# A change to a kernel

A Trainium2 kernel in raw Bass. Each change is traced through the code before it is run; then its result is given, and at the end why.

## The inputs

From the reference program:

~~~python
D_MODEL = 1024
BATCH = 1
SEQ = 512
DEPTH = 1
D_MIX = D_MODEL
A_HEADS = 8
A_HEAD_DIM = 64
A_WIDTH = A_HEADS * A_HEAD_DIM
IDX_HEADS = 8
IDX_DIM = 32
TOPK_MAX = 256
B_HEADS = 8
B_NOPE_DIM = 64
B_ROPE_DIM = 32
B_V_DIM = 64
B_WIDTH = B_HEADS * B_V_DIM
Q_LORA = 256
KV_LORA = 128
ROPE_THETA = 10000.0
Q_BLOCK = 128
DEEPNORM_ALPHA = (2 * DEPTH) ** 0.25
DEEPNORM_BETA = (8 * DEPTH) ** -0.25
LN_EPS = 1e-5
RMS_EPS = 1e-6
IN_SPLITS = (A_WIDTH, A_WIDTH, A_WIDTH, A_WIDTH, IDX_HEADS * IDX_DIM, IDX_DIM, IDX_HEADS,
             Q_LORA, KV_LORA, B_ROPE_DIM, B_WIDTH)
D_IN = sum(IN_SPLITS)
kernel_name = "hymba_dsa_mla_deepnorm_layer"
_drawn_inputs = setup_inputs
def setup_inputs(seed: int = 0) -> dict:
    key = jax.random.key(seed)
    ks = jax.random.split(key, 10)
    x = jax.random.normal(ks[0], (BATCH, SEQ, D_MODEL), jnp.float32)
    positions = jnp.broadcast_to(jnp.arange(SEQ, dtype=jnp.int32), (BATCH, SEQ))
    col_scale = jnp.concatenate([
        jnp.ones((2 * A_WIDTH,), jnp.float32),
        jnp.full((A_WIDTH,), DEEPNORM_BETA, jnp.float32),
        jnp.ones((D_IN - 3 * A_WIDTH,), jnp.float32)])
    w_in = jax.random.normal(ks[1], (DEPTH, D_MODEL, D_IN), jnp.float32) * (D_MODEL ** -0.5) * col_scale
    q_norm_g = 1.0 + 0.01 * jax.random.normal(ks[2], (DEPTH, Q_LORA), jnp.float32)
    w_uq = jax.random.normal(ks[3], (DEPTH, Q_LORA, B_HEADS * (B_NOPE_DIM + B_ROPE_DIM)), jnp.float32) * (Q_LORA ** -0.5)
    kv_norm_g = 1.0 + 0.01 * jax.random.normal(ks[4], (DEPTH, KV_LORA), jnp.float32)
    ukv_scale = jnp.concatenate([jnp.ones((B_NOPE_DIM,), jnp.float32),
                                 jnp.full((B_V_DIM,), DEEPNORM_BETA, jnp.float32)])
    w_ukv = (jax.random.normal(ks[5], (DEPTH, KV_LORA, B_HEADS, B_NOPE_DIM + B_V_DIM), jnp.float32)
             * (KV_LORA ** -0.5) * ukv_scale).reshape(DEPTH, KV_LORA, B_HEADS * (B_NOPE_DIM + B_V_DIM))
    w_out = jax.random.normal(ks[6], (DEPTH, D_MIX, D_MODEL), jnp.float32) * (D_MIX ** -0.5) * DEEPNORM_BETA
    ln_g = 1.0 + 0.01 * jax.random.normal(ks[7], (DEPTH, D_MODEL), jnp.float32)
    ln_b = 0.01 * jax.random.normal(ks[8], (DEPTH, D_MODEL), jnp.float32)
    return {"x": x, "positions": positions, "w_in": w_in, "q_norm_g": q_norm_g,
            "w_uq": w_uq, "kv_norm_g": kv_norm_g, "w_ukv": w_ukv, "w_out": w_out,
            "ln_g": ln_g, "ln_b": ln_b}
def setup_inputs(seed=0):
    import zlib
    import numpy as np
    out = dict(_drawn_inputs(seed))
    spreads = {}
    factors = {'q_norm_g': 8.0, 'w_uq': 3.33, 'kv_norm_g': 8.0, 'ln_g': 5.73, 'ln_b': 5.982}
    for name, (base, spread) in spreads.items():
        noise = np.random.default_rng([zlib.crc32(name.encode()), seed]).standard_normal(out[name].shape)
        drawn = base * np.exp(spread * noise) if base else spread * noise
        out[name] = __import__('jax').numpy.asarray(drawn.astype(out[name].dtype))
    for name, factor in factors.items():
        out[name] = (out[name] * factor).astype(out[name].dtype)
    return out
~~~

## The kernel

This version passes the check below. Parts that the changes do not touch are left out, as marked.

~~~python
import numpy as np
import concourse.bass as bass
from concourse import mybir
from contextlib import ExitStack
P = 128
SEQ, D_MODEL = 512, 1024
TT = SEQ // P
KT = D_MODEL // P
A_HEADS, A_DIM = 8, 64
A_WIDTH = A_HEADS * A_DIM
IDX_HEADS, IDX_DIM = 8, 32
TOP_K = min(256, SEQ // 4)
B_HEADS, NOPE, ROPE_D, V_DIM = 8, 64, 32, 64
B_QK = NOPE + ROPE_D
Q_LORA, KV_LORA = 256, 128
QL_T = Q_LORA // P
ALPHA = 2 ** 0.25
LN_EPS, RMS_EPS = 1e-5, 1e-6
BANK = 512
FREQ_A, FREQ_B = A_DIM // 2, ROPE_D // 2
NFREQ = FREQ_A + FREQ_B
NEG = -3.0e38
TAKEN = -3.3e38
def build(nc, x, xT, positions, freqs, w_in, q_norm_g, w_uq, kv_norm_g, w_ukv, w_out, ln_g, ln_b, out):
    f32, f32r, i32 = mybir.dt.float32, mybir.dt.float32r, mybir.dt.int32
    ACT, ALU = mybir.ActivationFunctionType, mybir.AluOpType
    c0 = 4 * A_WIDTH
    N_IDX = IDX_HEADS * IDX_DIM + IDX_DIM + IDX_HEADS
    N_LAT = Q_LORA + KV_LORA + ROPE_D
    GROUPS = [(c0, N_IDX), (c0 + N_IDX, N_LAT), (0, BANK), (A_WIDTH, BANK), (2 * A_WIDTH, BANK),
              (3 * A_WIDTH, BANK), (c0 + N_IDX + N_LAT, BANK)]
    G_IDX, G_LAT, G_Q, G_K, G_V, G_GA, G_GB = range(7)
    NG = len(GROUPS)
# ... lines 34 to 37 left out
    LOADS = [(w_in_v[:, 2 * q:2 * q + 2, c:c + n], n) for c, n in GROUPS for q in range(KT // 2)]
    C_UQN = 2 * len(LOADS)
    LOADS.append((w_uq_v[:, :, 0:B_HEADS * NOPE], B_HEADS * NOPE))
    C_UQP = 2 * len(LOADS)
    LOADS.append((w_uq_v[:, :, B_HEADS * NOPE:B_HEADS * B_QK], B_HEADS * ROPE_D))
    C_UKN = 2 * len(LOADS)
    C_UKV = C_UKN + 1
    LOADS.append((w_ukv_v, BANK))
    C_OUT = 2 * len(LOADS)
    LOADS += [(w_out_v[:, k], BANK) for k in range(KT)]
    NCHUNK = 2 * len(LOADS)
    RING = 8
    RPAIR = RING // 2
    def width(c):
        return LOADS[c // 2][1]
    ORDER = [3, 2, 1, 0]
    HEADS = A_HEADS
    NU_A = TT * HEADS
    NU = 2 * NU_A
    NPASS = 2 * TT
    NPAIR = TT * B_HEADS // 2
    def unit(u):
        v, h = divmod(u, HEADS)
        m = ORDER[v % TT]
        return v, m, h, (m + 1) * P
    O_AFTER = [NU_A + HEADS * (i + 1) + OT_AT - T_LAG for i in range(TT - 1)] + [NU]
# ... lines 64 to 71 left out
    OUT_AT = [NU_A + HEADS * (i + 1) + OT_AT + 2 for i in range(TT)]
    PIECES = [[slice(0, BANK), slice(BANK, D_MODEL)]] * (TT - 1) + [[slice(0, BANK), slice(BANK, BANK + BANK // 2),
                                                                    slice(BANK + BANK // 2, D_MODEL)]]
    slot_of = {x: n for n, x in enumerate(slots)}
    VB_ORDER = [3, 0, 1, 2]
    PAIR_AT = {NU_A + 2 * g + 2 + PV_LAG: g for g in range(NPAIR) if NU_A + 2 * g + 2 + PV_LAG < NU}
    PAIRS_LATE = NPAIR - len(PAIR_AT)
    base = -(-nc.sbuf_base // 64) * 64
    def sb(name, kib, shape, dt=f32):
        return nc.alloc_sbuf_tensor_at(name, shape, dt, offset=base + int(kib * 1024))
# ... lines 82 to 99 left out
    o_norm = sb("o_norm", 92, [P, A_WIDTH])
    obT = sb("obT", 92, [P, B_HEADS // 2, P])
    tmp = sb("tmp", 94, [P, 2, BANK])
    y = sb("y", 94, [P, D_MODEL])
# ... lines 104 to 113 left out
    q_tmp = sb("q_tmp", 130, [P, 2, BANK])
    vb = sb("vb", 130, [P, TT, B_HEADS * V_DIM])
    idx_tok = sb("idx_tok", 138, [P, TT, N_IDX])
    lat_tok = sb("lat_tok", 143, [P, TT, N_LAT])
# ... lines 118 to 122 left out
    probsT_b = sb("probsT_b", 162, [P, 3, 2, BANK], f32r)
    vb_parts = [sb(f"vb_parts{j}", kib, [P, B_HEADS // 2, 4, V_DIM], f32r) for j, kib in enumerate((174, 196, 130, 88))]
    probs = sb("probs", 16, [P, NPROBS, BANK])
    trig_tmp = sb("trig_tmp", 178, [P, 2, 2 * TT * NFREQ])
    probsT = sb("probsT", 26, [P, 3, BANK])
    causal = sb("causal", 194, [P, SEQ])
    score = sb("score", 196, [P, (2 + 3 + 4) * P])
    half_sum = sb("half_sum", 200, [P, 2, 2, P])
    trig = sb("trig", 200.5, [P, 2, TT, NFREQ])
    ident = sb("ident", 202, [P, P])
# ... lines 133 to 135 left out
    freq_sb = sb("freq_sb", 204.25, [P, NFREQ])
    crossed = sb("crossed", 204.5, [P, 2, P])
    def wo_lo(k, half):
        return (wo_lo_a if k < KT // 2 else wo_lo_b)[:, k % (KT // 2), half]
    def y_of(i):
        return y_last if i == TT - 1 else y
    SCORE_AT = {1: 0, 2: 2 * P, 3: 5 * P}
    at = 0
    def col(n):
        nonlocal at
        at += n
        return small[:, at - n:at]
# ... lines 148 to 154 left out
    with ExitStack() as ctx:
        ps = ctx.enter_context(nc.psum_tensor("ps", [P, 8, BANK], f32))
        acc, side = ps[:, 0:4], ps[:, 4:8]
        ps_o, ps_y, ps_s, ps_pT = ps[:, 0:2], ps[:, 2:4], ps[:, 4:6], ps[:, 6:8]
        def sem(name):
            return ctx.enter_context(nc.semaphore(name))
# ... lines 161 to 189 left out
        vb_hi_ready, vb_lo_dve, vb_lo_pool = sem("vb_hi_ready"), sem("vb_lo_dve"), sem("vb_lo_pool")
        pair_read, pair_crossed, pair_merged = sem("pair_read"), sem("pair_crossed"), sem("pair_merged")
        rinv_ready, gate_scaled, obT_ready = sem("rinv_ready"), sem("gate_scaled"), sem("obT_ready")
        o_ps_read, o_ready = sem("o_ps_read"), sem("o_ready")
        oT_hi_ready, oT_lo_ready = sem("oT_hi_ready"), sem("oT_lo_ready")
        out_ps_ready, out_ps_read, y_ready = sem("out_ps_ready"), sem("out_ps_read"), sem("y_ready")
        var_ready, rstd_ready = sem("var_ready"), sem("rstd_ready")
        dve_step = sem("dve_step")
        block = ctx.enter_context(nc.Block())
        F_IQ, F_IK = 0, 2 * (TT - 1)
        F_LOGIT = F_IK + 1
        F_LAT = F_LOGIT + (TT - 1) * IDX_HEADS
        F_QT = F_LAT + QL_T + 1
        F_KT = F_QT + A_HEADS // 2
        F_END = F_KT + A_HEADS // 2
        A_QPE = NG * TT
        A_QN = A_QPE + TT
        A_KN = A_QN + 4
        A_VB = A_KN + 4
        A_END = A_VB + TT
        A_QPET, A_KPET = A_END + 2, A_END + 6
        def seen(n):
            return 2 * (n // 4)
        def last_seen(fills, bank):
            return seen([n for n in fills if n % 4 == bank][-1]) + 2
        ACC_LAST = [last_seen([*range(A_END), A_QPET, A_QPET + 1, A_KPET], b) for b in range(4)]
        SIDE_LAST = [last_seen(range(F_END), b) for b in range(4)]
        def wait_chunk_used(eng, c):
            g, k = divmod(c, KT)
            if k < KT - 1:
                eng.wait_ge(chunk_used, (KT - 1) * g + k + 1)
            else:
                eng.wait_ge(acc_ready, TT * (g + 1))
        def wait_tok(eng, g, m):
            eng.wait_ge(acc_read[m], 2 * (g + 1))
        def out_ps(i, b):
            bank = (ps_s[:, 0], ps_s[:, 1], ps_o[:, 0])[b] if i == TT - 1 else ps_y[:, b]
            return bank[:, 0:PIECES[i][b].stop - PIECES[i][b].start]
        def pair_done(g):
            return NU_A + 2 * (g + 1)
        def wait_wo_hi(eng, j):
            if j < RING:
                eng.wait_ge(wo_hi_ready, j + 1)
            else:
                eng.wait_ge(w_hi_ready, C_OUT + j - RING + 1)
        @block.sync
        def _(sp):
            def load(q):
                if q >= RPAIR:
                    sp.wait_ge(w_lo_ready, 2 * (q - RPAIR) + 2)
                src, n = LOADS[q]
                s = 2 * (q % RPAIR)
                sp.dma_start(w_raw[:, s:s + 2, 0:n], src).then_inc(w_loaded[q % RPAIR], 16)
            xT_v = xT.rearrange("(k p) t -> p k t", p=P)
            for q, (a, b) in enumerate(((0, 1), (1, 2), (2, 4), (4, 6), (6, 8))):
                sp.dma_start(x_raw[:, a:b, :], xT_v[:, a:b, :]).then_inc(x_loaded[q], 16)
                if q >= 2:
                    load(q - 1)
                if q == 2:
                    sp.dma_start(pos_i[:, :], positions).then_inc(pos_loaded, 16)
                    sp.dma_start(freq_sb[:, :], freqs).then_inc(pos_loaded, 16)
            sp.dma_start(gq, q_norm_g).then_inc(norm_g_loaded, 16)
            sp.dma_start(gkv, kv_norm_g).then_inc(norm_g_loaded, 16)
            for q in range(RPAIR, C_OUT // 2):
                load(q)
            for n in range(F_KT, F_END):
                sp.wait_ge(side_read[n % 4], seen(n) + 2)
                h = 2 * (n - F_KT)
                for a in range(2):
                    sp.dma_start(kaT_swap[A_DIM * a:A_DIM * (a + 1), h:h + 2, :].bitcast(f32),
                                 kaT[A_DIM * (1 - a):A_DIM * (2 - a), h:h + 2, :].bitcast(f32)).then_inc(kaT_swapped, 16)
            sp.wait_ge(acc_ready, A_END + 2)
            for q in range(C_OUT // 2, C_OUT // 2 + RPAIR):
                load(q)
            sp.wait_ge(acc_read[2], ACC_LAST[2])
            sp.dma_start(kbT[NOPE:B_QK, 1:B_HEADS, :],
# ... lines 266 to 283 left out
        def _(pool):
# ... lines 285 to 293 left out
            def rotate_queries(m):
# ... lines 295 to 307 left out
                pool.tensor_tensor(src[:, :, 0], t1[:, :, 0], t2[:, :, 0], ALU.subtract).then_inc(q_rotated, 1)
                pool.tensor_tensor(src[:, :, 1], t1[:, :, 1], t2[:, :, 1], ALU.add).then_inc(q_rotated, 1)
            for c in range(C_OUT):
                n, s = width(c), c % RING
# ... lines 312 to 320 left out
            for m in range(TT):
# ... lines 322 to 325 left out
                    pool.wait_ge(qpe_rotated, 2 * m)
                n = B_HEADS * ROPE_D
                src, t1, t2 = (v.rearrange("p (h a f) -> p h a f", a=2, f=FREQ_B)
                               for v in (qpe_tok[:, m, :], tmp[:, 0, 0:n], tmp[:, 1, 0:n]))
                cos, sin = (trig[:, j, m, FREQ_A:NFREQ].unsqueeze(1).broadcast_to([P, B_HEADS, FREQ_B]) for j in (1, 0))
                for a in range(2):
                    pool.tensor_tensor(t1[:, :, a], src[:, :, a], cos, ALU.mult).then_inc(q_step, 1)
                    pool.tensor_tensor(t2[:, :, a], src[:, :, 1 - a], sin, ALU.mult).then_inc(q_step, 1)
                pool.wait_ge(q_step, 4 * (TT + m + 1))
                pool.tensor_tensor(src[:, :, 0], t1[:, :, 0], t2[:, :, 0], ALU.subtract).then_inc(qpe_rotated, 1)
                pool.tensor_tensor(src[:, :, 1], t1[:, :, 1], t2[:, :, 1], ALU.add).then_inc(qpe_rotated, 1)
            for j in (3, 2):
                pool.wait_ge(vb_hi_ready, VB_ORDER.index(j) + 1)
                pool.tensor_tensor(vb_parts[j][:, :, 1:3], vb[:, j, :].rearrange("p (q a d) -> p q a d", a=2, d=V_DIM),
                                   vb_parts[j][:, :, 0:4:3], ALU.subtract).then_inc(vb_lo_pool, 1)
            def scale_gate(i):
                m = ORDER[i]
                pool.wait_ge(rinv_ready, i + 1)
                wait_tok(pool, G_GB, m)
                g3 = gate[:, m, A_WIDTH:].rearrange("p (h d) -> p h d", h=HEADS)
                pool.tensor_tensor(g3, g3, rinv.unsqueeze(2).broadcast_to([P, HEADS, V_DIM]), ALU.mult).then_inc(gate_scaled, 1)
            for j in range(2 * KT):
                c = C_OUT + j
                pool.wait_ge(w_loaded[(c // 2) % RPAIR], 16 * (c // 2 // RPAIR + 1))
                wait_wo_hi(pool, j)
                if j == 0:
                    pool.wait_ge(scores_ready, NU_A)
                pool.tensor_tensor(wo_lo(j // 2, j % 2), w_raw[:, c % RING, :], wo_hi[:, j // 2, j % 2],
                                   ALU.subtract).then_inc(w_lo_ready, 1)
                if j == SCALE_AT:
                    scale_gate(0)
            def root(i):
                pool.wait_ge(var_ready, i + 1)
                pool.tensor_tensor(rstd, aggr[:, 2:3], minus_half[:, 0:1], ALU.pow).then_inc(rstd_ready, 1)
            scale_gate(1)
            root(0)
            scale_gate(2)
            scale_gate(3)
            root(1)
            root(2)
            root(3)
        @block.scalar
        def _(act):
            act.dma_start(w_raw[:, 0:2, 0:N_IDX], LOADS[0][0]).then_inc(w_loaded[0], 16)
            def split_hi(c):
                n, s = width(c), c % RING
                act.wait_ge(w_loaded[(c // 2) % RPAIR], 16 * (c // 2 // RPAIR + 1))
                if c >= C_OUT:
                    k, half = divmod(c - C_OUT, 2)
                    dst = wo_hi[:, k, half]
                else:
                    dst = w_hi[:, s, 0:n]
                    if c >= RING:
                        wait_chunk_used(act, c - RING)
                act.activation(dst, w_raw[:, s, 0:n], ACT.Copy).then_inc(w_hi_ready, 1)
            def evac_group(g):
                dst = {G_IDX: idx_tok, G_LAT: lat_tok, G_Q: q_tok, G_K: k_tok, G_V: va}.get(g, gate)
                off = A_WIDTH if g == G_GB else 0
                n = GROUPS[g][1]
                if g == G_GA:
                    act.wait_ge(relu_used, (TT - 1) * IDX_HEADS)
                    act.wait_ge(kpe_rotated, TT)
                    act.wait_ge(side_ready, F_LAT + QL_T + 1)
                for m in range(TT):
                    act.wait_ge(acc_ready, TT * g + m + 1)
                    act.activation(dst[:, m, off:off + n], acc[:, m, 0:n],
                                   ACT.Silu if g in (G_GA, G_GB) else ACT.Copy).then_inc(acc_read[m], 2)
            for k in range(KT):
                act.wait_ge(x_loaded[k if k < 2 else 1 + k // 2], 16)
                act.activation(x_hi[:, k, :], x_raw[:, k, :], ACT.Copy).then_inc(x_hi_ready, 1)
                split_hi(k)
            def evac_idxT(n):
                act.wait_ge(side_ready, n + 1)
                if n < F_IK:
                    m, quad = divmod(n, 2)
                    dst = iqT[:, 4 * quad:4 * quad + 4, m * P:(m + 1) * P]
                else:
                    dst = ikT[:, :].rearrange("p (a b) -> p a b", a=4)
                act.activation(dst, side[:, n % 4].rearrange("p (a b) -> p a b", a=4), ACT.Copy).then_inc(side_read[n % 4], 2)
            def relu_unit(i):
                n, N = F_LOGIT + i, (2 + i // IDX_HEADS) * P
                act.wait_ge(side_ready, n + 1)
                if i >= 4:
                    act.wait_ge(relu_used, i - 3)
                act.activation(relu[:, i % 4, 0:N], side[:, n % 4, 0:N], ACT.Relu, scale=IDX_DIM ** -0.5).then_inc(side_read[n % 4], 2)
            def evac_lat_hi():
                act.wait_ge(norm_g_loaded, 32)
                for t in range(QL_T + 1):
                    n = F_LAT + t
                    act.wait_ge(side_ready, n + 1)
                    act.activation(latT_hi[:, t, :], side[:, n % 4], ACT.Copy,
                                   scale=gq[:, t:t + 1] if t < QL_T else gkv).then_inc(lat_hi_ready, 1)
            def high_parts(first, i):
                dst, n = (qaT if first == F_QT else kaT), first + i
                act.wait_ge(side_ready, n + 1)
                for a in range(2):
                    rows = slice(A_DIM * a, A_DIM * (a + 1))
                    act.activation(dst[rows, 2 * i + a, :], side[rows, n % 4], ACT.Copy).then_inc(a_hi_ready, 1)
            for g in range(NG):
                nxt = KT * (g + 1)
                for j in range(KT - 1):
                    if nxt + j < C_OUT and not (g == G_IDX and j == KT - 2):
                        split_hi(nxt + j)
                    if g == G_IDX and j == 2:
                        act.wait_ge(trig_arg_ready, 1)
                        act.activation(trig[:, :, :, :].rearrange("p a t f -> p (a t f)"), trig_tmp[:, 0, :],
                                       ACT.Sin).then_inc(trig_ready, 1)
                    if g == G_Q:
# ... lines 434 to 439 left out
                        else:
                            for i in range(4 * (j - 2), 4 * (j - 1)):
                                relu_unit(i)
                    if g == G_GA and j >= QT_AT:
                        high_parts(F_QT, j - QT_AT)
                    if g == G_GB and j >= KT_AT:
                        high_parts(F_KT, j - KT_AT)
                evac_group(g)
# ... lines 448 to 465 left out
            def evac_qpeT(j):
                quad, r = divmod(j, 2)
                act.wait_ge(acc_ready, A_END + quad + 1)
                ins = act.activation(qbT[NOPE:B_QK, 4 * quad + r, :], ps_y[32 * r:32 * r + 32, quad], ACT.Copy)
                if r == 1:
                    ins.then_inc(acc_read[2 + quad], 1)
            def exp_unit(u):
                N = unit(u)[3]
                act.wait_ge(masked_ready, u + 1)
                act.activation(probs[:, u % NPROBS, 0:N], probs[:, u % NPROBS, 0:N], ACT.Exp, bias=neg_max[:, u % 8:u % 8 + 1],
                               scale=-1.0, accum_out=row_sum[:, u:u + 1]).then_inc(probs_ready, 1)
# ... lines 477 to 486 left out
            def copy_probsT(u):
                N = unit(u)[3]
                act.wait_ge(transposed, slot_of[u] + 1)
                if u >= 3:
                    act.wait_ge(pv_done, u - 2)
                dst = probsT[:, u % 3, 0:N] if u < NU_A else probsT_b[:, u % 3, 0, 0:N]
                act.activation(dst, ps_pT[:, slot_of[u] % 2, 0:N], ACT.Copy).then_inc(probsT_copied, 1)
            def copy_oT_hi(i, b):
                n = slot_of[i, b]
                if i >= 2 and b == 0:
                    act.wait_ge(out_ps_ready, 2 * (i - 1))
                if b == 0:
                    act.wait_ge(transposed, n + 1)
                    src = ps_pT[:, n % 2].rearrange("p (a b) -> p a b", a=4)
                else:
                    act.wait_ge(obT_ready, i + 1)
                    src = obT[:, :, :]
                act.activation((oT0, oT1)[i % 2][:, 0, 4 * b:4 * b + 4, :], src, ACT.Copy).then_inc(oT_hi_ready, 1)
            def vb_high(n):
                j = VB_ORDER[n]
                if n == 1:
                    act.wait_ge(scores_ready, NU_A)
                    act.wait_ge(masked_ready, NU_A)
                if j == 2:
                    act.wait_ge(vb_lo_dve, 2)
                act.activation(vb_parts[j][:, :, 0:4:3], vb[:, j, :].rearrange("p (q a d) -> p q a d", a=2, d=V_DIM),
                               ACT.Copy).then_inc(vb_hi_ready, 1)
            def cross_pair(g):
                act.wait_ge(pair_read, g + 1)
                if g >= 2:
                    act.wait_ge(pair_merged, 2 * (g - 1))
                act.activation(crossed[0:V_DIM, g % 2], half_sum[V_DIM:P, g % 2, 0], ACT.Copy).then_inc(pair_crossed, 1)
                act.activation(crossed[V_DIM:P, g % 2], half_sum[0:V_DIM, g % 2, 1], ACT.Copy).then_inc(pair_crossed, 1)
            for u in range(NU + T_LAG):
                if u >= T_LAG:
                    copy_probsT(u - T_LAG)
                i, j = divmod(u - NU_A, HEADS)
                if 0 < i < TT and j == OT_AT:
                    copy_oT_hi(i - 1, 0)
                if 0 < i < TT and j == OT_AT + 2:
                    copy_oT_hi(i - 1, 1)
                g = PAIR_AT.get(u - 1)
                if g is not None:
                    cross_pair(g)
# ... lines 531 to 544 left out
                if u == NU_A + 1:
                    vb_high(3)
            for g in range(NPAIR - PAIRS_LATE, NPAIR):
                cross_pair(g)
            copy_oT_hi(TT - 1, 0)
            copy_oT_hi(TT - 1, 1)
        @block.vector
        def _(dve):
            count = [0]
            def step(ins):
                ins.then_inc(dve_step, 1)
                count[0] += 1
                return count[0]
            def after(ins):
                dve.wait_ge(dve_step, step(ins))
            V = nc.vector
            def x_low(k):
                dve.wait_ge(x_loaded[k if k < 2 else 1 + k // 2], 16)
                dve.wait_ge(x_hi_ready, k + 1)
                V.tensor_tensor(x_lo[:, k, :], x_raw[:, k, :], x_hi[:, k, :], ALU.subtract).then_inc(x_lo_ready, 1)
# ... lines 565 to 568 left out
            ROUND = 1.5 * 2 ** 23
# ... lines 570 to 580 left out
            for half in range(2):
                s = slice(half * nt, (half + 1) * nt)
                last = step(V.tensor_scalar(turns[:, s], ang[:, s], float(1 / two_pi), 0.25 * half, ALU.mult, ALU.add))
            x_low(4)
            dve.wait_ge(dve_step, last)
            after(V.tensor_scalar(turns, turns, ROUND, ROUND, ALU.add, ALU.subtract))
            x_low(5)
            for c in (C1, C2, C3):
                after(V.scalar_tensor_tensor(out=ang, in0=turns, scalar=-c, in1=ang, op0=ALU.mult, op1=ALU.add))
            x_low(6)
            after(V.tensor_scalar(ang[:, nt:], ang[:, nt:], float(np.pi / 2), None, ALU.add))
            x_low(7)
            V.tensor_scalar(ang, ang, 3.1415925, -3.1415925, ALU.min, ALU.max).then_inc(trig_arg_ready, 1)
            def rope(dst, src, m, heads, half, f0, wait=None):
# ... lines 595 to 605 left out
                step(V.tensor_tensor(d4[:, :, 0], t1[:, :, 0], t2[:, :, 0], ALU.subtract))
                after(V.tensor_tensor(d4[:, :, 1], t1[:, :, 1], t2[:, :, 1], ALU.add))
            nrot = (IDX_HEADS + 1) * IDX_DIM
            dve.wait_ge(trig_ready, 1)
# ... lines 610 to 632 left out
            for m in range(TT):
                wait_tok(dve, G_LAT, m)
                for j, (a, b) in enumerate(((0, Q_LORA), (Q_LORA, Q_LORA + KV_LORA))):
                    src = lat_tok[:, m, a:b]
                    last = step(V.tensor_tensor_reduce(out=tmp[:, m % 2, a:b], in0=src, in1=src, scale=1.0, scalar=0.0,
                                                       op0=ALU.mult, op1=ALU.add, accum_out=ssq[:, 2 * m + j:2 * m + j + 1]))
                dve.wait_ge(dve_step, last)
            ssq2, lat_r2 = (v.rearrange("p (t j) -> p t j", j=2) for v in (ssq, lat_r))
            for j, n in enumerate((Q_LORA, KV_LORA)):
                last = step(V.tensor_scalar(lat_r2[:, :, j], ssq2[:, :, j], 1.0 / n, RMS_EPS, ALU.mult, ALU.add))
            dve.wait_ge(dve_step, last)
            dve.sem_inc(lat_ms_ready, 1)
# ... lines 645 to 653 left out
            for i in range((TT - 1) * IDX_HEADS):
                m, h = 1 + i // IDX_HEADS, i % IDX_HEADS
                N = (m + 1) * P
# ... lines 657 to 661 left out
                V.scalar_tensor_tensor(out=sc, in0=relu[:, i % 4, 0:N], scalar=iw[:, m * IDX_HEADS + h:m * IDX_HEADS + h + 1],
                                       in1=causal[:, SEQ - N:SEQ] if h == 0 else sc, op0=ALU.mult,
                                       op1=ALU.add).then_inc(relu_used, 1)
            dve.wait_ge(relu_used, (TT - 1) * IDX_HEADS)
            spans = [score[:, SCORE_AT[m]:SCORE_AT[m] + (m + 1) * P] for m in range(1, TT)]
# ... lines 667 to 685 left out
            for first, dst in ((F_QT, qaT), (F_KT, kaT)):
                for h in range(A_HEADS):
                    n, a = first + h // 2, h % 2
                    rows, low = slice(A_DIM * a, A_DIM * (a + 1)), slice(A_DIM * (1 - a), A_DIM * (2 - a))
                    dve.wait_ge(a_hi_ready, 2 * (n - F_QT) + a + 1)
                    ins = V.tensor_tensor(dst[low, h, :], side[rows, n % 4], dst[rows, h, :], ALU.subtract)
                    if a == 1:
                        ins.then_inc(side_read[n % 4], 2)
            def evac_qpeT(j):
                quad, r = divmod(j, 2)
                dve.wait_ge(acc_ready, A_END + quad + 1)
                ins = V.tensor_copy(qbT[NOPE:B_QK, 4 * quad + 2 + r, :], ps_y[64 + 32 * r:96 + 32 * r, quad])
                if r == 1:
                    ins.then_inc(acc_read[2 + quad], 1)
            def mask_unit(u):
                v, m, h, N = unit(u)
                a = v < TT
                bias = spans[m - 1] if a and m > 0 else causal[:, SEQ - N:SEQ]
                scale = (A_DIM if a else B_QK) ** -0.5
                dve.wait_ge(scores_ready, u + 1)
# ... lines 706 to 709 left out
                V.tensor_tensor_reduce(out=probs[:, u % NPROBS, 0:N], in0=ps_s[:, u % 2, 0:N], in1=bias, scale=-scale,
                                       scalar=3.0e38, op0=ALU.add, op1=ALU.min,
                                       accum_out=neg_max[:, u % 8:u % 8 + 1]).then_inc(masked_ready, 1)
            for first, dst in ((A_QN, qbT), (A_KN, kbT)):
# ... lines 714 to 718 left out
                        mask_unit(u)
            def normalise(v):
                dve.wait_ge(pv_done, HEADS * (v + 1))
                after(V.reciprocal(rinv, row_sum[:, HEADS * v:HEADS * (v + 1)]))
                V.tensor_tensor(o_norm[:, :].rearrange("p (h d) -> p h d", h=HEADS),
                                ps_o[:, v % 2].rearrange("p (h d) -> p h d", h=HEADS),
                                rinv.unsqueeze(2).broadcast_to([P, HEADS, A_DIM]), ALU.mult).then_inc(o_ps_read, 1)
            def apply_gate(v):
                m = ORDER[v % TT]
                cols = slice(A_WIDTH * (v // TT), A_WIDTH * (v // TT + 1))
                dve.wait_ge(o_ps_read, v + 1)
                wait_tok(dve, G_GA, m)
                V.tensor_tensor(gate[:, m, cols], o_norm[:, :], gate[:, m, cols], ALU.mult).then_inc(o_ready, 1)
            def copy_oT_lo(i, b):
                dst = (oT0, oT1)[i % 2]
                dve.wait_ge(oT_hi_ready, 2 * i + b + 1)
                src = ps_pT[:, slot_of[i, b] % 2].rearrange("p (a b) -> p a b", a=4) if b == 0 else obT[:, :, :]
                V.tensor_tensor(dst[:, 1, 4 * b:4 * b + 4, :], src, dst[:, 0, 4 * b:4 * b + 4, :],
                                ALU.subtract).then_inc(oT_lo_ready, 1)
            def probs_low(u):
                N, w = unit(u)[3], u % 3
                dve.wait_ge(probsT_copied, u + 1)
                V.tensor_tensor(probsT_b[:, w, 1, 0:N], ps_pT[:, slot_of[u] % 2, 0:N], probsT_b[:, w, 0, 0:N],
                                ALU.subtract).then_inc(probsT_lo_ready, 1)
            def vb_low(n):
                j = VB_ORDER[n]
                dve.wait_ge(vb_hi_ready, n + 1)
                V.tensor_tensor(vb_parts[j][:, :, 1:3], vb[:, j, :].rearrange("p (q a d) -> p q a d", a=2, d=V_DIM),
                                vb_parts[j][:, :, 0:4:3], ALU.subtract).then_inc(vb_lo_dve, 1)
            def read_pair(g):
                dve.wait_ge(pv_done, pair_done(g))
                bank = ps_o[:, g % 2].rearrange("p (h a t) -> p h t a", h=2, a=2)
                if g >= 2:
                    dve.wait_ge(pair_merged, 2 * (g - 1))
                V.tensor_reduce(half_sum[:, g % 2], bank, mybir.AxisListType.X, ALU.add).then_inc(pair_read, 1)
            def merge_pair(g):
                dve.wait_ge(pair_crossed, 2 * (g + 1))
                if g % 4 == 0 and g > 0:
                    dve.wait_ge(oT_lo_ready, 2 * (g // 4))
                for a in range(2):
                    rows = slice(V_DIM * a, V_DIM * (a + 1))
                    V.tensor_tensor(obT[rows, g % 4], half_sum[rows, g % 2, a], crossed[rows, g % 2],
                                    ALU.add).then_inc(pair_merged, 1)
            def row_sums(v):
                dve.wait_ge(probs_ready, HEADS * (v + 1))
                if v > TT:
                    dve.wait_ge(gate_scaled, v - TT)
                V.reciprocal(rinv, row_sum[:, HEADS * v:HEADS * (v + 1)]).then_inc(rinv_ready, 1)
            def gate_obT(i):
                n = slot_of[i, 1]
                dve.wait_ge(transposed, n + 1)
                dve.wait_ge(pair_merged, 8 * (i + 1))
                V.tensor_tensor(obT[:, :, :], obT[:, :, :], ps_pT[:, n % 2].rearrange("p (a b) -> p a b", a=4),
                                ALU.mult).then_inc(obT_ready, 1)
            def wo_high(j):
                c = C_OUT + j
                dve.wait_ge(w_loaded[(c // 2) % RPAIR], 16 * (c // 2 // RPAIR + 1))
                if j == 0:
                    dve.wait_ge(acc_ready, A_END)
                V.tensor_copy(wo_hi[:, j // 2, j % 2], w_raw[:, c % RING, :]).then_inc(wo_hi_ready, 1)
            def ln_residual(i, b):
                cols, v = PIECES[i][b], y_of(i)
                src = out_ps(i, b)
                if b == 0:
                    dve.wait_ge(xres_loaded[i % 2], 16 * (i // 2 + 1))
                    if 0 < i < TT - 1:
                        dve.wait_ge(stored, 32 * i)
                dve.wait_ge(out_ps_ready, 2 * i + b + 1)
                V.scalar_tensor_tensor(out=v[:, cols], in0=x_res[:, i % 2, cols], scalar=ALPHA, in1=src,
                                       op0=ALU.mult, op1=ALU.add).then_inc(out_ps_read, 1)
                dve.wait_ge(out_ps_read, 2 * i + b + 1)
                n = BANK if i < TT - 1 else BANK // 2
                for a in range(cols.start // n, cols.stop // n):
                    step(V.bn_stats(stats[:, 6 * a:6 * a + 6], v[:, a * n:(a + 1) * n]))
            def ln_stats(i):
                dve.wait_ge(dve_step, count[0])
                after(V.bn_aggr(aggr[:, 0:2], stats[:, 0:12 if i < TT - 1 else 24]))
                V.tensor_scalar(aggr[:, 2:3], aggr[:, 1:2], LN_EPS, None, ALU.add).then_inc(var_ready, 1)
            def ln_centre(i, b):
                cols, v = PIECES[i][b], y_of(i)
                if i == 0 and b == 0:
                    dve.wait_ge(ln_loaded, 32)
                step(V.scalar_tensor_tensor(out=v[:, cols], in0=v[:, cols], scalar=aggr[:, 0:1], in1=lng[:, cols],
                                            op0=ALU.subtract, op1=ALU.mult))
            def ln_scale(i, b):
                cols, v = PIECES[i][b], y_of(i)
                dve.wait_ge(dve_step, count[0])
                dve.wait_ge(rstd_ready, i + 1)
                V.scalar_tensor_tensor(out=v[:, cols], in0=v[:, cols], scalar=rstd, in1=lnb[:, cols],
                                       op0=ALU.mult, op1=ALU.add).then_inc(y_ready, 1)
            def ln_schedule(t):
                u = OUT_AT[t]
                return [(u + 5, lambda: ln_residual(t, 0)), (u + 8, lambda: ln_residual(t, 1)), (u + 9, lambda: ln_stats(t)),
                        (u + 9, lambda: ln_centre(t, 0)), (u + 10, lambda: ln_centre(t, 1)),
                        (u + 10, lambda: ln_scale(t, 0)), (u + 11, lambda: ln_scale(t, 1))]
            for u in range(NU):
                if u >= 2:
                    mask_unit(u)
                if u - T_LAG >= NU_A:
                    probs_low(u - T_LAG)
                if u == NU_A + 1:
                    vb_low(1)
                    vb_low(2)
                v, j = divmod(u, HEADS)
                i = v - TT
                if 0 < v <= TT and j == PV_LAG:
                    normalise(v - 1)
                if 0 < v <= TT and j == PV_LAG + 1:
                    apply_gate(v - 1)
                if v > TT and j == 2:
                    row_sums(v - 1)
                if 0 <= u - PET_AT - 1 < 4:
                    evac_qpeT(u - PET_AT - 1)
                if 0 <= u - WO_EARLY < RING:
                    wo_high(u - WO_EARLY)
                if 0 < i and j == OT_AT:
                    copy_oT_lo(i - 1, 0)
                if 0 < i and j == OT_AT + 1:
                    gate_obT(i - 1)
                if 0 < i and j == OT_AT + 2:
                    copy_oT_lo(i - 1, 1)
                if u in PAIR_AT:
                    read_pair(PAIR_AT[u])
                if u - 1 in PAIR_AT:
                    merge_pair(PAIR_AT[u - 1])
                for t in range(TT - 2):
                    for at_u, take in ln_schedule(t):
                        if at_u == u:
                            take()
            late = [take for at_u, take in ln_schedule(TT - 3) if at_u >= NU]
            probs_low(NU - 2)
            read_pair(NPAIR - 3)
            probs_low(NU - 1)
            row_sums(NPASS - 1)
            merge_pair(NPAIR - 3)
            for take in late[:-2]:
                take()
            read_pair(NPAIR - 2)
            for take in late[-2:]:
                take()
            merge_pair(NPAIR - 2)
            read_pair(NPAIR - 1)
            merge_pair(NPAIR - 1)
            copy_oT_lo(TT - 1, 0)
            gate_obT(TT - 1)
            copy_oT_lo(TT - 1, 1)
            for t in range(TT - 2, TT):
                pieces = range(len(PIECES[t]))
                for b in pieces:
                    ln_residual(t, b)
                ln_stats(t)
                for b in pieces:
                    ln_centre(t, b)
                for b in pieces:
                    ln_scale(t, b)
        @block.tensor
        def _(pe):
            mm = nc.tensor.matmul
            def products(dst, pairs, start, stop):
                for j, (a, b) in enumerate(pairs):
                    ins = mm(dst, a, b, start=start and j == 0, stop=stop and j == len(pairs) - 1)
                return ins
            def group(g, beside=None):
                n = GROUPS[g][1]
                for k in range(KT):
                    c = KT * g + k
                    s = c % RING
                    if c == 0:
                        pe.wait_ge(x_hi_ready, 1)
                        pe.wait_ge(w_hi_ready, 1)
                        for j, (xp, wp) in enumerate(((x_hi, w_hi), (x_lo, w_hi), (x_hi, w_lo))):
                            if j > 0:
                                pe.wait_ge((x_lo_ready, w_lo_ready)[j - 1], 1)
                            for m in range(TT):
                                ins = mm(acc[:, m, 0:n], xp[:, 0, m * P:(m + 1) * P], wp[:, 0, 0:n], start=j == 0, stop=False)
                        ins.then_inc(chunk_used, 1)
                        continue
                    if g == 0:
# ... lines 897 to 900 left out
                    for m in range(TT):
                        if k == 0 and g > 0:
                            pe.wait_ge(acc_read[m], 2 * g)
                        t = slice(m * P, (m + 1) * P)
                        wh, wl = w_hi[:, s, 0:n], w_lo[:, s, 0:n]
                        ins = products(acc[:, m, 0:n], ((x_hi[:, k, t], wh), (x_hi[:, k, t], wl), (x_lo[:, k, t], wh)),
# ... lines 907 to 913 left out
            def fill(n):
                if n >= 4:
                    pe.wait_ge(side_read[n % 4], seen(n))
                return side[:, n % 4]
# ... lines 918 to 930 left out
            def idx_logits(i):
                m, h = 1 + i // IDX_HEADS, i % IDX_HEADS
                N = (m + 1) * P
                bank = fill(F_LOGIT + i)
                if i == 0:
                    for n in range(F_IK - 3, F_IK + 1):
                        pe.wait_ge(side_read[n % 4], seen(n) + 2)
                mm(bank[:, 0:N], iqT[:, h, (m - 1) * P:m * P], ikT[:, 0:N], start=True, stop=True).then_inc(side_ready, 1)
            def lat_transposes():
                pe.wait_ge(lat_normed, 2 * TT)
                for t in range(QL_T + 1):
                    bank = fill(F_LAT + t)
                    for m in range(TT):
                        ins = nc.tensor.transpose(bank[:, m * P:(m + 1) * P], lat_tok[:, m, t * P:(t + 1) * P], ident[:, :])
                    ins.then_inc(side_ready, 1)
            def a_transposes(first, i):
                src, bank = (q_tok if first == F_QT else k_tok), fill(first + i)
                for m in range(TT):
                    if i == 0:
                        if first == F_QT:
                            pe.wait_ge(q_rotated, 2 * (m + 1))
                        else:
                            pe.wait_ge(k_rotated, m + 1)
                    ins = nc.tensor.transpose(bank[:, m * P:(m + 1) * P], src[:, m, i * P:(i + 1) * P], ident[:, :])
                ins.then_inc(side_ready, 1)
            def beside(g, k):
                if g == G_Q:
# ... lines 958 to 960 left out
                    else:
                        for i in range(4 * (k - 2), 4 * (k - 1)):
                            idx_logits(i)
                if g == G_V and k == KT - 1:
                    lat_transposes()
                if g == G_GA and k >= QT_AT:
                    a_transposes(F_QT, k - QT_AT)
                if g == G_GB and k >= KT_AT:
                    a_transposes(F_KT, k - KT_AT)
            pe.wait_ge(warm_ready, 1)
# ... lines 971 to 974 left out
            def wait_chunk(c):
                pe.wait_ge(w_hi_ready, c + 1)
                pe.wait_ge(w_lo_ready, c + 1)
# ... lines 978 to 981 left out
            for m in range(TT):
                pe.wait_ge(acc_read[m], seen(A_QPE + m))
                t0 = slice(m * P, (m + 1) * P)
                for t in range(QL_T):
                    s = (C_UQP + t) % RING
# ... lines 987 to 989 left out
            for p in range(4):
                pe.wait_ge(acc_read[p], seen(A_QN + p))
                for t in range(QL_T):
                    s, cols = (C_UQN + t) % RING, slice(p * P, (p + 1) * P)
                    ins = products(acc[:, p], ((w_hi[:, s, cols], latT_hi[:, t, :]), (w_hi[:, s, cols], latT_lo[:, t, :]),
                                               (w_lo[:, s, cols], latT_hi[:, t, :])), t == 0, t == QL_T - 1)
                ins.then_inc(acc_ready, 1)
            def scores(u):
# ... lines 998 to 1001 left out
                else:
                    pe.wait_ge(masked_ready, u - 1)
                t = slice(m * P, (m + 1) * P)
                if v < TT:
                    if u == 0:
# ... lines 1007 to 1022 left out
            for p in range(4):
                pe.wait_ge(acc_read[p], seen(A_KN + p))
                s, cols = C_UKN % RING, slice(p * P, (p + 1) * P)
                products(acc[:, p], ((w_hi[:, s, cols], latT_hi[:, QL_T, :]), (w_hi[:, s, cols], latT_lo[:, QL_T, :]),
                                     (w_lo[:, s, cols], latT_hi[:, QL_T, :])), True, True).then_inc(acc_ready, 1)
            def qpe_transposes():
                pe.wait_ge(qpe_rotated, 2 * TT)
                for quad in range(2):
                    pe.wait_ge(acc_read[2 + quad], seen(A_QPET + quad))
                    for m in range(TT):
                        ins = nc.tensor.transpose(ps_y[:, quad, m * P:(m + 1) * P], qpe_tok[:, m, quad * P:(quad + 1) * P], ident[:, :])
                    ins.then_inc(acc_ready, 1)
            def kpe_transposes():
                pe.wait_ge(kpe_rotated, TT)
                pe.wait_ge(acc_read[2], seen(A_KPET))
                for m in range(TT):
                    ins = nc.tensor.transpose(ps_y[0:ROPE_D, 0, m * P:(m + 1) * P], kpe_tok[:, m, :], ident[:, :])
                ins.then_inc(acc_ready, 1)
            for m in range(TT):
                pe.wait_ge(acc_read[m], seen(A_VB + m))
                s, t0 = C_UKV % RING, slice(m * P, (m + 1) * P)
                products(acc[:, m], ((latT_hi[:, QL_T, t0], w_hi[:, s, :]), (latT_hi[:, QL_T, t0], w_lo[:, s, :]),
                                     (latT_lo[:, QL_T, t0], w_hi[:, s, :])), True, True).then_inc(acc_ready, 1)
            def slot(n):
                if n < 2:
                    pe.wait_ge(side_read[2 + n], SIDE_LAST[2 + n])
                elif not isinstance(slots[n - 2], int):
                    i, b = slots[n - 2]
                    pe.wait_ge(*((oT_lo_ready, 2 * i + 1), (obT_ready, i + 1))[b])
                elif slots[n - 2] < NU_A:
                    pe.wait_ge(probsT_copied, slots[n - 2] + 1)
                else:
                    pe.wait_ge(probsT_lo_ready, slots[n - 2] - NU_A + 1)
                return ps_pT[:, n % 2]
            def transposes(u):
                v, m, h, N = unit(u)
                bank = slot(slot_of[u])
                pe.wait_ge(probs_ready, u + 1)
                for j in range(m + 1):
                    ins = nc.tensor.transpose(bank[:, j * P:(j + 1) * P], probs[:, u % NPROBS, j * P:(j + 1) * P], ident[:, :])
                ins.then_inc(transposed, 1)
# ... lines 1064 to 1095 left out
            def o_transposes(i, b):
                m = ORDER[i]
                bank = slot(slot_of[i, b])
                if b == 0:
                    pe.wait_ge(o_ready, i + 1)
                else:
                    pe.wait_ge(gate_scaled, i + 1)
                for j in range(4):
                    ins = nc.tensor.transpose(bank[:, j * P:(j + 1) * P], gate[:, m, (4 * b + j) * P:(4 * b + j + 1) * P], ident[:, :])
                ins.then_inc(transposed, 1)
            def out_products(i, a, z):
                last = i == TT - 1
                for n in range(a, z):
                    b, r = divmod(n, 3 * KT)
                    k, j = divmod(r, 3)
                    cols = PIECES[i][b]
                    half, wcols = cols.start // BANK, slice(cols.start % BANK, cols.start % BANK + cols.stop - cols.start)
                    if b == 0 and j == 0 and k in (0, KT // 2):
                        pe.wait_ge(oT_hi_ready, 2 * i + 1 + (k > 0))
                        pe.wait_ge(oT_lo_ready, 2 * i + 1 + (k > 0))
                    if n == 0:
                        if i == 0:
                            pe.wait_ge(w_lo_ready, C_OUT + 2 * KT)
                    if r == 0:
                        if last:
                            if b < 2:
                                pe.wait_ge(masked_ready, NU)
                            else:
                                pe.wait_ge(pair_read, NPAIR - 1)
                        elif i == 0:
                            pe.wait_ge(acc_read[2 + b], ACC_LAST[2 + b])
# ... lines 1127 to 1131 left out
                        ins.then_inc(out_ps_ready, 1)
            oT = (oT0, oT1)
            NSTEP = 6 * KT
            per = NSTEP // HEADS
            for u in range(NU + PV_LAG):
                if 2 <= u < NU:
                    scores(u)
                if 0 <= u - T_LAG < NU:
                    transposes(u - T_LAG)
                if u - PV_LAG >= 0:
                    outputs(u - PV_LAG)
                if u == PET_AT:
                    qpe_transposes()
                if u == PET_AT + 6:
                    kpe_transposes()
                i, j = divmod(u - NU_A, HEADS)
                if 0 < i < TT and OT_AT <= j < OT_AT + 2:
                    o_transposes(i - 1, j - OT_AT)
                for t in range(TT - 1):
                    if 0 <= u - OUT_AT[t] < HEADS:
                        out_products(t, per * (u - OUT_AT[t]), per * (u - OUT_AT[t] + 1))
            done = per * (NU + PV_LAG - OUT_AT[TT - 2])
            out_products(TT - 2, done, NSTEP - LAST_STEPS)
            for b in range(2):
                o_transposes(TT - 1, b)
            out_products(TT - 2, NSTEP - LAST_STEPS, NSTEP)
            out_products(TT - 1, 0, 3 * KT * len(PIECES[TT - 1]))
LAST_STEPS = 6
NWARM = 9
T_LAG, PV_LAG = 2, 4
NPROBS = 4
OT_AT = 5
QT_AT, KT_AT = 4, 4
PET_AT = 8
WO_EARLY, WO_LATE = 12, 38
SCALE_AT = 12
VB_EARLY = 20
Q_ROTATE_AT = [28, 33, 38, 43]
def kernel(**inputs):
    import concourse.bacc as bacc
    from concourse.bass_utils import run_bass_kernel_spmd
    nc = bacc.Bacc("TRN2", target_bir_lowering=False, num_devices=1)
    a = {n: np.asarray(v) for n, v in inputs.items()}
    uq = a["w_uq"][0].reshape(Q_LORA, B_HEADS, B_QK)
    ukv = a["w_ukv"][0].reshape(KV_LORA, B_HEADS, NOPE + V_DIM)
    def parts(w, n):
        return np.concatenate([w[:, :, :n].reshape(w.shape[0], -1), w[:, :, n:].reshape(w.shape[0], -1)], axis=1)
    freqs = np.concatenate([np.float32(10000.0) ** (-np.arange(0, d, 2, dtype=np.float32) / np.float32(d))
                            for d in (A_DIM, ROPE_D)]).astype(np.float32)
    arrays = {
        "x": a["x"][0],
        "xT": a["x"][0].T,
        "positions": a["positions"][0].reshape(TT, P).T,
        "freqs": np.tile(freqs, (P, 1)),
        "w_in": a["w_in"][0],
        "q_norm_g": a["q_norm_g"][0].reshape(QL_T, P).T,
        "w_uq": parts(uq, NOPE),
        "kv_norm_g": a["kv_norm_g"][0].reshape(1, P).T,
        "w_ukv": parts(ukv, NOPE),
        "w_out": a["w_out"][0],
        "ln_g": a["ln_g"],
        "ln_b": a["ln_b"],
    }
    arrays = {n: np.ascontiguousarray(v) for n, v in arrays.items()}
    aps = {n: nc.dram_tensor(f"in_{n}", v.shape, mybir.dt.from_np(v.dtype), kind="ExternalInput").ap()
           for n, v in arrays.items()}
    out = nc.dram_tensor("out_y", (SEQ, D_MODEL), mybir.dt.float32, kind="ExternalOutput").ap()
    build(nc, out=out, **aps)
    r = run_bass_kernel_spmd(nc, [{f"in_{n}": v for n, v in arrays.items()}], core_ids=[0])
    return r.results[0]["out_y"].reshape(1, SEQ, D_MODEL)
~~~

## The check

Each version is built for the chip and then run in the instruction-level simulator with its race detector on. The run must end, and the outputs must be finite and agree with the reference within bounds. A version can fail by a data race, a semaphore race, a deadlock, NaN or inf, wrong values, a read of memory that it has not written, or a refusal by the build. The simulator fills memory that was never written with NaN and refuses most reads of bytes that still belong to an earlier tile.

## Change 1, to the kernel above

~~~diff
--- before.py
+++ after.py
@@ -227,6 +227,16 @@
             return bank[:, 0:PIECES[i][b].stop - PIECES[i][b].start]
         def pair_done(g):
             return NU_A + 2 * (g + 1)
+        def merge_pair(eng, g):
+            eng.wait_ge(pair_crossed, 2 * (g + 1))
+            if g % 4 == 0 and g > 0:
+                eng.wait_ge(oT_lo_ready, 2 * (g // 4))
+            for a in range(2):
+                rows = slice(V_DIM * a, V_DIM * (a + 1))
+                eng.tensor_tensor(obT[rows, g % 4], half_sum[rows, g % 2, a], crossed[rows, g % 2],
+                                  ALU.add).then_inc(pair_merged, 1)
+                if g >= POOL_PAIRS:
+                    eng.wait_ge(pair_merged, 2 * g + a + 1)
         def wait_wo_hi(eng, j):
             if j < RING:
                 eng.wait_ge(wo_hi_ready, j + 1)
@@ -358,10 +368,15 @@
                 pool.wait_ge(var_ready, i + 1)
                 pool.tensor_tensor(rstd, aggr[:, 2:3], minus_half[:, 0:1], ALU.pow).then_inc(rstd_ready, 1)
             scale_gate(1)
-            root(0)
-            scale_gate(2)
-            scale_gate(3)
-            root(1)
+            for g in range(POOL_PAIRS, NPAIR):
+                merge_pair(pool, g)
+                if g == 9:
+                    root(0)
+                if g == 10:
+                    scale_gate(2)
+                if g == NPAIR - 3:
+                    scale_gate(3)
+                    root(1)
             root(2)
             root(3)
         @block.scalar
@@ -751,14 +766,6 @@
                 if g >= 2:
                     dve.wait_ge(pair_merged, 2 * (g - 1))
                 V.tensor_reduce(half_sum[:, g % 2], bank, mybir.AxisListType.X, ALU.add).then_inc(pair_read, 1)
-            def merge_pair(g):
-                dve.wait_ge(pair_crossed, 2 * (g + 1))
-                if g % 4 == 0 and g > 0:
-                    dve.wait_ge(oT_lo_ready, 2 * (g // 4))
-                for a in range(2):
-                    rows = slice(V_DIM * a, V_DIM * (a + 1))
-                    V.tensor_tensor(obT[rows, g % 4], half_sum[rows, g % 2, a], crossed[rows, g % 2],
-                                    ALU.add).then_inc(pair_merged, 1)
             def row_sums(v):
                 dve.wait_ge(probs_ready, HEADS * (v + 1))
                 if v > TT:
@@ -839,8 +846,8 @@
                     copy_oT_lo(i - 1, 1)
                 if u in PAIR_AT:
                     read_pair(PAIR_AT[u])
-                if u - 1 in PAIR_AT:
-                    merge_pair(PAIR_AT[u - 1])
+                if u - 1 in PAIR_AT and PAIR_AT[u - 1] < POOL_PAIRS:
+                    merge_pair(V, PAIR_AT[u - 1])
                 for t in range(TT - 2):
                     for at_u, take in ln_schedule(t):
                         if at_u == u:
@@ -850,15 +857,12 @@
             read_pair(NPAIR - 3)
             probs_low(NU - 1)
             row_sums(NPASS - 1)
-            merge_pair(NPAIR - 3)
             for take in late[:-2]:
                 take()
             read_pair(NPAIR - 2)
             for take in late[-2:]:
                 take()
-            merge_pair(NPAIR - 2)
             read_pair(NPAIR - 1)
-            merge_pair(NPAIR - 1)
             copy_oT_lo(TT - 1, 0)
             gate_obT(TT - 1)
             copy_oT_lo(TT - 1, 1)
@@ -1164,6 +1168,7 @@
 QT_AT, KT_AT = 4, 4
 PET_AT = 8
 WO_EARLY, WO_LATE = 12, 38
+POOL_PAIRS = 8
 SCALE_AT = 12
 VB_EARLY = 20
 Q_ROTATE_AT = [28, 33, 38, 43]
~~~

### Trace

1. Hunks in diff order.
 - Hunk 1 adds an outer `merge_pair(eng, g)`. It reads `half_sum` and `crossed`, writes `obT`, waits `pair_crossed` and `oT_lo_ready`, increments `pair_merged`, and for `g >= POOL_PAIRS` waits on its own increment.
 - Hunk 2 makes GpSimd run merges 8 to 15, with `root(0)`, `scale_gate(2)`, `scale_gate(3)` and `root(1)` placed among them.
 - Hunk 3 removes the vector block's `merge_pair(g)`.
 - Hunk 4 limits the vector loop's merges to `PAIR_AT[u - 1] < POOL_PAIRS`.
 - Hunk 5 removes the tail merges 13, 14 and 15 from the vector queue.
 - Hunk 6 sets `POOL_PAIRS = 8`.

2. Constants. `NU_A = 32`, `NU = 64`, `NPAIR = 16`. `PAIR_AT` maps u = 38 + 2g to g while u < 64, so g = 0..12 fall in the loop (g = 12 at u = 62) and 13, 14, 15 are late. Reads of pairs 8, 9, 10, 11, 12 are at u = 54, 56, 58, 60, 62. Vector merges are g = 0..7, the last at u = 53. GpSimd takes 8..15, so each pair is merged exactly once and `pair_merged` still ends at 32.

3. Names and operands. `obT`, `half_sum`, `crossed` and `ALU` are all bound in `build`, and `V_DIM` and `POOL_PAIRS` are module globals set before `kernel` calls `build`. `V` is `nc.vector`, an engine object that takes `wait_ge`. All operands are fp32 in SBUF, so the skill's PSUM rule that bars GpSimd is not touched. Rows start at 0 or 64 for output and both inputs, with shape [64, 128]. This is legal on both engines.

4. `pair_merged` now has two incrementing engines. Can a low wait be met by GpSimd's increments while a vector one is outstanding? GpSimd's first, for g = 8, follows `eng.wait_ge(pair_crossed, 18)`, hence `cross_pair(8)`, hence `pair_read` 9, hence `read_pair(8)` at u = 54. In that same iteration, earlier in the vector code, stands `gate_obT(1)` (i = 2, j = 6) with `dve.wait_ge(pair_merged, 8 * (i + 1))`, which is 16. All sixteen vector increments have therefore landed before GpSimd can add the 17th.

5. GpSimd's own waits. For g = 8, a = 0 the wait is 17, for a = 1 it is 18; for g = 12 they are 25 and 26; for g = 15 they are 31 and 32. Each value needs exactly the increment just issued, so GpSimd never has two outstanding increments here. Values above 16 come from one engine in order, each awaited before the next.

6. Reuse of `half_sum` and `crossed`. `read_pair(g)` waits `2 * (g - 1)`, i.e. both halves of merge g - 2. For g = 10 that is 18, GpSimd's merge 8; for g = 15 it is 28, merge 13. `cross_pair(g)` waits the same value before overwriting `crossed[:, g % 2]`. In the other direction, `pair_crossed` 2(g + 1) follows the scalar copies, which follow `pair_read` g + 1. Reads and overwrites are thus semaphore-ordered across engines, and no order of the vector queue was being relied on that has vanished.

7. `obT` across engines. Merge 8 writes slot 0, which `copy_oT_lo(1, 1)` and `copy_oT_hi(1, 1)` read. The wait is `oT_lo_ready` 4, incremented by `copy_oT_lo(1, 1)` at u = 55 after its wait on `oT_hi_ready` 4. Both readers are done, as is `gate_obT(1)`. Merges 9 to 11 follow on the same sequencer. Merge 12 waits 6, from `copy_oT_lo(2, 1)` at u = 63. `gate_obT(2)` at u = 62 waits 24, merges through 11, and `gate_obT(3)` waits 32. `o_norm` shares offset 92, but its last use is `apply_gate(3)` at u = 37, far upstream of the vector instructions that GpSimd waits on.

8. Could the eight Q7 cores see each other's stale data, as the Trainium skill's GPSIMD reference warns for consecutive Pool instructions? The merge inputs were written by the vector and scalar engines and awaited. The two halves write different partitions, with a wait after each. `scale_gate` and `root` do not read `obT`. That warning has nothing to bite on.

9. Deadlock, first interleaving: `root(0)` after merge 9. The vector queue blocks in `ln_scale(0, 0)` at u = OUT_AT[0] + 10 = 57 on `rstd_ready` 1. That needs merge 9, hence `cross_pair(9)` in the scalar loop at u = 57, which needs `read_pair(9)` (u = 56, already issued) and `pair_merged` 16. Before it the scalar queue runs `copy_probsT(55)`, needing transposes whose printed inputs come from vector work at u ≤ 56. `ln_stats(0)` at u = 56 gives `var_ready` 1. Previously the vector queue itself waited `pair_crossed` 20 at u = 57, ahead of this point, so this adds no new upstream dependency. Merge 8 needs only u = 55 work. It moves on.

10. Second: `scale_gate(2)` after merge 10. It needs `rinv_ready` 3 from `row_sums(6)` at u = 58, whose `gate_scaled` 2 comes from `scale_gate(1)`, placed before all merges. `read_pair(10)` is in the same u = 58. `gate_obT(2)` at u = 62 needs the transposes gated by `gate_scaled` 3 and merge 11; `read_pair(11)` at u = 60 needs merge 9 only. Merge 11 then needs `cross_pair(11)` at scalar u = 61. Nothing here waits on vector u = 62.

11. Third, the tail. `read_pair(13)` needs 24. `row_sums(7)` needs `gate_scaled` 3, reached after merge 10. Late `ln_stats(1)` gives `var_ready` 2. `read_pair(14)` needs 26, merge 12, whose `oT_lo_ready` 6 came at u = 63. Then `ln_scale(1, 0)` needs `root(1)`, behind merge 13 and `scale_gate(3)`: `pair_crossed` 28 follows `read_pair(13)`, and `rinv_ready` 4 follows `row_sums(7)`, both issued earlier. `read_pair(15)` needs 28, merge 13. `gate_obT(3)` needs 32, from merges 14 and 15, with scalar `cross_pair(14)` and `cross_pair(15)` placed before `copy_oT_hi(3, 0)`. `root(2)` and `root(3)` come after merge 15, and the vector queue asks for them only after `gate_obT(3)`. No cycle.

12. Removed waits: the vector queue no longer waits on `pair_crossed` for g ≥ 8. Did a later vector access need it? The only rewritten buffers are `half_sum` (guarded by `pair_merged`) and `obT` (guarded by 24 and 32, which imply the crossings). `rinv`, `rstd` and `gate` keep their waits and GpSimd order. `outputs` is left out, but it cannot use `pair_merged` values that changed meaning, since the counts per pair are unchanged.

13. Values: the same add of the same fp32 operands on another engine. The riskiest new access is GpSimd's write of `obT` at g = 8 while counting on a shared semaphore; `dve.wait_ge(pair_merged, 8 * (i + 1))` in `gate_obT(1)` and `oT_lo_ready` 4 close it. No fault was found, so the forecast is a pass, with residual risk in the left-out lines.

Verdict before the run: it passes the check (chance of passing: 88 in 100).

### Result

The version passed the check.

## Why change 1 passed

A near version failed with a data race:

~~~text
RaceCondition: Serialization hazard (Pool instruction with Q7 core 0 reading SBUF partitions 64-79 then Pool instruction with Q7 core 4 reading SBUF partitions 64-79): the earlier instruction is Pool instruction #146 and engine Pool is only synchronized with Pool instructions through #142 when the current instruction issues; two Q7 cores both reading, or both writing, the same 16 SBUF partitions at the same time can corrupt data and hang the Pool engine (seen on trn2 hardware). Make the Pool engine wait for the earlier instruction's completion before it issues the current one.
Earlier instruction:
[cut]
~~~

From that version to this one:

~~~diff
--- before.py
+++ after.py
@@ -236,4 +236,6 @@
                 eng.tensor_tensor(obT[rows, g % 4], half_sum[rows, g % 2, a], crossed[rows, g % 2],
                                   ALU.add).then_inc(pair_merged, 1)
+                if g >= POOL_PAIRS:
+                    eng.wait_ge(pair_merged, 2 * g + a + 1)
         def wait_wo_hi(eng, j):
             if j < RING:
~~~

The weak place is the pair of adds that `merge_pair` issues on GpSimd for each `g >= POOL_PAIRS`. The first uses `rows` 0 to 63, the second 64 to 127. As the message shows with core 0 on 64-79, Q7 cores count from the operand's start partition, so in the second add core 0 takes partitions 64-79. In a Pool instruction that starts at partition 0 and covers all 128 partitions, core 4 takes the same 64-79.

The line that keeps this right is `eng.wait_ge(pair_merged, 2 * g + a + 1)`. GpSimd waits for each half before issuing its next instruction, whether that is the next half, `root` or `scale_gate`.

The near version lacks only that wait and its `if`. Its message names a Pool instruction with core 0 reading 64-79, then one with core 4 reading 64-79, while Pool is synchronized only through #142 and the earlier one is #146. The printed part does not name the instructions. The earlier is likely an `a = 1` half, and the later a start-0 instruction over all 128 partitions, such as `root` or `scale_gate`.

The deciding rule comes from the message. The across-engine orders rest on `pair_crossed`, `pair_merged` and `oT_lo_ready`.

On a chip. No chip run of this version is shown, and a pass in the simulator leaves that open.

The trace in hindsight. The forecast was right, but step 8 asked only about stale reads and did not see the real risk. It says "That warning has nothing to bite on", arguing from stale data and different written partitions; that holds for stale reads alone. The true hazard is two cores reading the same 16 partitions, 64-79, in two Pool instructions with no completion wait between them; partition sets of the two halves do not decide it, core numbering does. Step 8 did cite "a wait after each", the line that protects. Step 13 names the wrong access as the riskiest: the near version failed on Pool operands with different start partitions, not on the write of `obT` at g = 8 or the shared semaphore. Step 5 recounts right: 17 and 18 for g = 8, 31 and 32 for g = 15. Steps 4, 6 and 7 hold for the across-engine orders. Steps 9 to 11 lean partly on left-out lines (`outputs`, `scores`, `out_products`); the pass settles the deadlock doubt for the simulator.

To carry over. When work on partitions starting at 64 moves to GpSimd, map each Pool operand to Q7 cores from its own start partition, and check for a completion wait before the next Pool instruction whose start differs.
